# Second-layer-norm tail of the last 128 rows: full-width row sums, square-and-accumulate variance and a square-root-based scale

A Trainium2 kernel in Tile, reviewed for correctness before it was run.

## The reference

~~~python
import math
import jax, jax.numpy as jnp
from jax import lax
import numpy as np
D_MODEL = 1024
BATCH = 1
SEQ = 256
DEPTH = 1
N_HEADS = 8
HEAD_DIM = 64
ATTN_WIDTH = N_HEADS * HEAD_DIM
MOBA_BLOCK = 256
MOBA_TOPK = 3
Q_CHUNK = 64
ROPE_THETA = 500000.0
ROT_DIM = HEAD_DIM // 4
CONV_GROUPS = 8
CONV_WIDTH = 512
CONV_K = 3
D_FF = 2816
FFN_CONV_K = 3
GATE_WIDTH = 2 * D_MODEL
IN_WIDTH = 3 * ATTN_WIDTH + 3 * CONV_WIDTH + GATE_WIDTH
DEEPNORM_ALPHA = (2.0 * DEPTH) ** 0.25
DEEPNORM_BETA = (8.0 * DEPTH) ** -0.25
LN_EPS = 1e-5
kernel_name = "hybrid_moba_shortconv_convffn_deepnorm"
def layer_norm(x, g, b):
    xf = x.astype(jnp.float32)
    mu = jnp.mean(xf, axis=-1, keepdims=True)
    var = jnp.mean(jnp.square(xf - mu), axis=-1, keepdims=True)
    y = (xf - mu) * lax.rsqrt(var + LN_EPS) * g.astype(jnp.float32) + b.astype(jnp.float32)
    return y.astype(x.dtype)
def causal_dwconv(x, w):
    k = w.shape[0]
    return lax.conv_general_dilated(
        x, w[:, None, :].astype(x.dtype), window_strides=(1,), padding=[(k - 1, 0)],
        dimension_numbers=("NWC", "WIO", "NWC"), feature_group_count=x.shape[-1])
def rope_tables(positions, dtype):
    inv_freq = ROPE_THETA ** (-jnp.arange(0, ROT_DIM, 2, dtype=jnp.float32) / ROT_DIM)
    ang = positions.astype(jnp.float32)[..., None] * inv_freq
    return jnp.cos(ang)[:, :, None, :].astype(dtype), jnp.sin(ang)[:, :, None, :].astype(dtype)
def apply_partial_rope(x, cos, sin):
    xr, xp = x[..., :ROT_DIM], x[..., ROT_DIM:]
    x1, x2 = xr[..., :ROT_DIM // 2], xr[..., ROT_DIM // 2:]
    rot = jnp.concatenate([x1 * cos - x2 * sin, x2 * cos + x1 * sin], axis=-1)
    return jnp.concatenate([rot, xp], axis=-1)
def moba_attention(q, k, v):
    bsz, s, h, dh = q.shape
    nb = -(-s // MOBA_BLOCK)
    s_pad = nb * MOBA_BLOCK
    pad = ((0, 0), (0, s_pad - s), (0, 0), (0, 0))
    k_blk = jnp.pad(k, pad).reshape(bsz, nb, MOBA_BLOCK, h, dh).transpose(0, 3, 1, 2, 4)
    v_blk = jnp.pad(v, pad).reshape(bsz, nb, MOBA_BLOCK, h, dh).transpose(0, 3, 1, 2, 4)
    k_mean = jnp.mean(k_blk.astype(jnp.float32), axis=3)
    topk = min(MOBA_TOPK, nb)
    scale = 1.0 / math.sqrt(dh)
    nqc = s // Q_CHUNK
    q_c = q.reshape(bsz, nqc, Q_CHUNK, h, dh).transpose(0, 1, 3, 2, 4).reshape(bsz * nqc, h, Q_CHUNK, dh)
    b_idx = jnp.repeat(jnp.arange(bsz, dtype=jnp.int32), nqc)
    c_idx = jnp.tile(jnp.arange(nqc, dtype=jnp.int32), bsz)
    head_ix = jnp.arange(h)[:, None, None]
    blk_ids = jnp.arange(nb, dtype=jnp.int32)
    in_blk = jnp.arange(MOBA_BLOCK, dtype=jnp.int32)
    in_chunk = jnp.arange(Q_CHUNK, dtype=jnp.int32)
    def chunk_body(args):
        qc, b, c = args
        kb, vb, km = k_blk[b], v_blk[b], k_mean[b]
        q_pos = c * Q_CHUNK + in_chunk
        own = (c * Q_CHUNK) // MOBA_BLOCK
        s_blk = jnp.einsum("hqd,hnd->hqn", qc.astype(jnp.float32), km)
        s_blk = jnp.where((blk_ids < own)[None, None, :], s_blk, -jnp.inf)
        _, sel = lax.top_k(s_blk, topk)
        valid = sel < own
        k_sel = kb[head_ix, sel]
        v_sel = vb[head_ix, sel]
        s_sel = jnp.einsum("hqd,hqjtd->hqjt", qc, k_sel, preferred_element_type=jnp.float32) * scale
        s_sel = jnp.where(valid[..., None], s_sel, -jnp.inf).reshape(h, Q_CHUNK, topk * MOBA_BLOCK)
        k_own = lax.dynamic_index_in_dim(kb, own, axis=1, keepdims=False)
        v_own = lax.dynamic_index_in_dim(vb, own, axis=1, keepdims=False)
        s_own = jnp.einsum("hqd,htd->hqt", qc, k_own, preferred_element_type=jnp.float32) * scale
        key_pos = own * MOBA_BLOCK + in_blk
        s_own = jnp.where(key_pos[None, None, :] <= q_pos[None, :, None], s_own, -jnp.inf)
        p = jax.nn.softmax(jnp.concatenate([s_sel, s_own], axis=-1), axis=-1).astype(v.dtype)
        p_sel = p[..., :topk * MOBA_BLOCK].reshape(h, Q_CHUNK, topk, MOBA_BLOCK)
        p_own = p[..., topk * MOBA_BLOCK:]
        return (jnp.einsum("hqjt,hqjtd->hqd", p_sel, v_sel)
                + jnp.einsum("hqt,htd->hqd", p_own, v_own))
    o = lax.map(chunk_body, (q_c, b_idx, c_idx))
    return o.reshape(bsz, nqc, h, Q_CHUNK, dh).transpose(0, 1, 3, 2, 4).reshape(bsz, s, h * dh)
def setup_inputs(seed: int = 0) -> dict:
    key = jax.random.key(seed)
    ks = jax.random.split(key, 16)
    f32 = jnp.float32
    nrm = lambda k, shape, s: jax.random.normal(k, shape, f32) * s
    return {
        "x": jax.random.normal(ks[0], (BATCH, SEQ, D_MODEL), f32),
        "positions": jnp.broadcast_to(jnp.arange(SEQ, dtype=jnp.int32), (BATCH, SEQ)),
        "w_in": nrm(ks[1], (DEPTH, D_MODEL, IN_WIDTH), D_MODEL ** -0.5),
        "b_gate": nrm(ks[2], (DEPTH, GATE_WIDTH), 0.1),
        "w_attn_out": nrm(ks[3], (DEPTH, ATTN_WIDTH, D_MODEL), ATTN_WIDTH ** -0.5),
        "conv_w_mix": nrm(ks[4], (DEPTH, CONV_K, CONV_WIDTH), CONV_K ** -0.5),
        "w_conv_out": nrm(ks[5], (DEPTH, CONV_WIDTH, D_MODEL), CONV_WIDTH ** -0.5),
        "w_o": nrm(ks[6], (DEPTH, D_MODEL, D_MODEL), DEEPNORM_BETA * D_MODEL ** -0.5),
        "ln1_g": 1.0 + nrm(ks[7], (DEPTH, D_MODEL), 0.02),
        "ln1_b": nrm(ks[8], (DEPTH, D_MODEL), 0.02),
        "w_up": nrm(ks[9], (DEPTH, D_MODEL, 2 * D_FF), D_MODEL ** -0.5),
        "conv_w_ffn": nrm(ks[10], (DEPTH, FFN_CONV_K, 2 * D_FF), FFN_CONV_K ** -0.5),
        "w_down": nrm(ks[11], (DEPTH, D_FF, D_MODEL), DEEPNORM_BETA * D_FF ** -0.5),
        "ln2_g": 1.0 + nrm(ks[12], (DEPTH, D_MODEL), 0.02),
        "ln2_b": nrm(ks[13], (DEPTH, D_MODEL), 0.02),
    }
def reference(x, positions, w_in, b_gate, w_attn_out, conv_w_mix, w_conv_out, w_o,
              ln1_g, ln1_b, w_up, conv_w_ffn, w_down, ln2_g, ln2_b):
    bsz, s, _ = x.shape
    cos, sin = rope_tables(positions, x.dtype)
    a = ATTN_WIDTH
    c = CONV_WIDTH
    for l in range(DEPTH):
        proj = x @ w_in[l]
        q = proj[..., 0:a].reshape(bsz, s, N_HEADS, HEAD_DIM)
        k = proj[..., a:2 * a].reshape(bsz, s, N_HEADS, HEAD_DIM)
        v = proj[..., 2 * a:3 * a].reshape(bsz, s, N_HEADS, HEAD_DIM)
        off = 3 * a
        gate_b = proj[..., off:off + c]
        gate_c = proj[..., off + c:off + 2 * c]
        h_in = proj[..., off + 2 * c:off + 3 * c]
        gates = jax.nn.sigmoid(proj[..., off + 3 * c:] + b_gate[l])
        g_att, g_cnv = gates[..., :D_MODEL], gates[..., D_MODEL:]
        q = apply_partial_rope(q, cos, sin)
        k = apply_partial_rope(k, cos, sin)
        y_att = moba_attention(q, k, v) @ w_attn_out[l]
        y_cnv = (gate_b * causal_dwconv(gate_c * h_in, conv_w_mix[l])) @ w_conv_out[l]
        mix = (g_att * y_att + g_cnv * y_cnv) @ w_o[l]
        x = layer_norm(DEEPNORM_ALPHA * x + mix, ln1_g[l], ln1_b[l])
        u = causal_dwconv(x @ w_up[l], conv_w_ffn[l])
        f = (jax.nn.silu(u[..., :D_FF]) * u[..., D_FF:]) @ w_down[l]
        x = layer_norm(DEEPNORM_ALPHA * x + f, ln2_g[l], ln2_b[l])
    return x
_drawn_inputs = setup_inputs
def setup_inputs(seed=0):
    import zlib
    import numpy as np
    out = dict(_drawn_inputs(seed))
    spreads = {}
    factors = {'b_gate': 5.188, 'ln1_g': 2.749, 'ln1_b': 2.867, 'ln2_g': 2.891, 'ln2_b': 2.747}
    for name, (base, spread) in spreads.items():
        noise = np.random.default_rng([zlib.crc32(name.encode()), seed]).standard_normal(out[name].shape)
        drawn = base * np.exp(spread * noise) if base else spread * noise
        out[name] = __import__('jax').numpy.asarray(drawn.astype(out[name].dtype))
    for name, factor in factors.items():
        out[name] = (out[name] * factor).astype(out[name].dtype)
    return out
~~~

## The kernel before

This version passed the check below.

Parts that the change does not touch are left out, as marked.

~~~python
import math
from contextlib import ExitStack
import concourse.bass as bass
import concourse.tile as tile
from concourse import mybir
from concourse._compat import with_exitstack
F32 = mybir.dt.float32
F32R = mybir.dt.float32r
BF16 = mybir.dt.bfloat16
I32 = mybir.dt.int32
AF = mybir.ActivationFunctionType
ALU = mybir.AluOpType
P = 128
S = 256
D = 1024
KT = D // P
H = 8
HD = 64
AW = 512
CW = 512
DFF = 2816
NP = DFF // P
ALPHA = 2.0 ** 0.25
EPS = 1e-5
SCALE = 1.0 / math.sqrt(HD)
NEG = -1e30
INV_FREQ = [1.0, 0.1939227432012558, 0.03760603070259094, 0.007292664609849453,
            0.0014142135623842478, 0.00027424818836152554, 5.318295734468848e-05,
            1.0313385246263351e-05]
TWO_PI = 6.283185307179586
PI_LO = 3.1415925
MAGIC = 12582912.0
def two_pi_parts(n, bits):
    parts, rest = [], TWO_PI
    for _ in range(n):
        e = math.floor(math.log2(rest))
        q = 2.0 ** (e - bits + 1)
        c = math.floor(rest / q) * q
        parts.append(c)
        rest -= c
    parts.append(rest)
    return parts
CHUNK = 2048
PIECES = {0: (0, 768, 1280, 1792), 1: (0, 768, 1792)}
OFF_B, OFF_C, OFF_H, OFF_G = 3 * AW, 3 * AW + CW, 3 * AW + 2 * CW, 3 * AW + 3 * CW
TAIL = 8
LAST = 4
def plan():
    chunks, units, first = [], [], {}
    def chunk(*us):
        c, off = len(chunks), 0
        chunks.append([])
        for k, n, blocks in us:
            chunks[c].append(len(units))
            units.append((c, off, k, n, blocks))
            off += k * n
        assert off <= CHUNK
# ... lines 58 to 83 left out
    for half in range(2):
        chunk(*[(2, 512, [("w_up", k, k + 1, c, c + 256) for k in (4 * half + 2 * u, 4 * half + 2 * u + 1)
                          for c in (0, DFF)]) for u in range(2)])
    for c in range(1, NP // 2):
        mark(("ug", c))
        cols("w_up", c * 256)
        mark(("uv", c))
        cols("w_up", DFF + c * 256)
        d = c - 1
        if 0 <= 2 * d < NP - TAIL:
            mark(("dn", d))
            rows("w_dn", 2 * d)
    for d in range((NP - TAIL) // 2, NP // 2):
        if ("dn", d) not in first:
            mark(("dn", d))
            rows("w_dn", 2 * d)
    return chunks, units, first
def transfers(chunks, units):
    out, at = [], 0
    for c, us in enumerate(chunks):
        end = units[us[-1]][1] + units[us[-1]][2] * units[us[-1]][3]
        cuts = PIECES.get(c, (0, end))
        assert cuts[-1] == end
        out.append([])
        for a, b in zip(cuts, cuts[1:]):
            out[c].append((a, b, at))
            at += P * (b - a)
    return out
@with_exitstack
def layer_kernel(ctx: ExitStack, tc: tile.TileContext, x, wpack, cpack, ln1_g, ln1_b, ln2_g, ln2_b, out):
    nc = tc.nc
    cst = ctx.enter_context(tc.tile_pool(name="cst", bufs=1))
    big = ctx.enter_context(tc.tile_pool(name="big", bufs=1))
    wp = ctx.enter_context(tc.tile_pool(name="wp", bufs=1))
    tmp = ctx.enter_context(tc.tile_pool(name="tmp", bufs=1))
    psum = ctx.enter_context(tc.tile_pool(name="psum", bufs=4, space=bass.MemoryType.PSUM))
    single = ExitStack()
    ps_pool = single.enter_context(tc.tile_pool(name="ps", bufs=4, space=bass.MemoryType.PSUM))
    ctx.enter_context(tc.manual_schedule())
    def acc_bank(name):
        return psum.tile([P, 512], F32, tag="acc", name=name)
    def ps_bank(name):
        return ps_pool.tile([P, 512], F32, tag="ps", name=name)
    def scratch(shape, name, bufs=None, tag="scr"):
        return tmp.tile(shape, F32, tag=tag, name=name, bufs=bufs or 6)
    xr = big.tile([P, 2, D], F32, tag="x", name="xr")
    RAW_BUFS, HL_BUFS = 3, 9
    chunks, plan_units, U = plan()
    blocks = transfers(chunks, plan_units)
    units = [dict(chunk=c, off=off, shape=(k, n), h=None, l=None) for c, off, k, n, _ in plan_units]
    raws = []
    XR_CHUNK = 20
    def issue_dma(c):
        while len(raws) <= c and len(raws) < len(chunks):
            i = len(raws)
            t = wp.tile([P, CHUNK], F32, tag="raw", name=f"raw{i}", bufs=RAW_BUFS)
            raws.append(t)
            for a, b, off in blocks[i]:
                nc.sync.dma_start(t[:, a:b], wpack[off:off + P * (b - a)].rearrange("(p n) -> p n", p=P))
            if i == XR_CHUNK:
                nc.sync.dma_start(xr, x[0].rearrange("(t p) d -> p t d", p=P))
    LAST_UNITS = [U[("dn", i // 2)] + i % 2 for i in range(NP - LAST, NP)]
    rowsum = cst.tile([P, LAST], F32, name="rowsum")
    unread = []
    def alloc(u, part, tag):
        k, n = units[u]["shape"]
        units[u][part] = wp.tile([P, k, n], F32R, tag=tag, name=f"{tag}{u}", bufs=HL_BUFS)
    def split_start(u):
        issue_dma(units[u]["chunk"] + RAW_BUFS - 1)
        alloc(u, "h", "wh")
        alloc(u, "l", "wl")
    def split_h(u):
        issue_dma(units[u]["chunk"] + RAW_BUFS - 1)
        alloc(u, "h", "wh")
        nc.scalar.activation(units[u]["h"], raw_of(u), AF.Copy)
        if u in LAST_UNITS:
            j = LAST_UNITS.index(u)
            if j == 0:
                unread.append(big.tile([P, LAST, 512], F32, tag="x", name="unread"))
            nc.scalar.activation(unread[0][:, j], raw_of(u)[:, 0, 512:D], AF.Copy, accum_out=rowsum[:, j:j + 1])
    def split_l(u):
        alloc(u, "l", "wl")
        nc.vector.tensor_tensor(units[u]["l"], raw_of(u), units[u]["h"].bitcast(F32), op=ALU.subtract)
    def raw_of(u):
        un = units[u]
        k, n = un["shape"]
        return raws[un["chunk"]][:, un["off"]:un["off"] + k * n].rearrange("p (k n) -> p k n", k=k)
    def split_part(u, k0, k1, eng=None):
        un = units[u]
        hl_split(un["h"][:, k0:k1], un["l"][:, k0:k1], raw_of(u)[:, k0:k1], eng)
    def split(u, eng=None):
        if u < len(units) and units[u]["h"] is None:
            split_start(u)
            split_part(u, 0, units[u]["shape"][0], eng)
        elif u < len(units) and units[u]["l"] is None:
            split_l(u)
    def low(l, src, h):
        nc.vector.tensor_tensor(l, src, h.bitcast(F32), op=ALU.subtract)
    def hl_split(h, l, src, eng=None):
        nc.scalar.activation(h, src, AF.Copy)
        (eng or nc.vector).tensor_tensor(l, src, h.bitcast(F32), op=ALU.subtract)
    ident = cst.tile([P, P], F32, name="ident")
    nc.gpsimd.memset(ident, 0.0)
    nc.gpsimd.affine_select(out=ident, in_=ident, compare_op=ALU.not_equal, fill=1.0, base=0,
                            pattern=[[-1, P]], channel_multiplier=1)
    issue_dma(1)
    warm = ps_bank("warm")
    def warm_up(n):
        some = nc.const_aps.tensor(1.0, (P, P), BF16)
        for i in range(n):
            nc.tensor.matmul(warm[:, 0:P], some, some, start=True, stop=True)
    warm_up(33)
    mask = cst.tile([P, 384], F32, name="mask")
    for c in range(3):
        nc.gpsimd.memset(mask[:, c * P:(c + 1) * P], 0.0)
    nc.gpsimd.affine_select(out=mask[:, 256:384], in_=mask[:, 256:384], compare_op=ALU.is_ge, fill=NEG, base=0,
                            pattern=[[-1, P]], channel_multiplier=1)
    nc.gpsimd.affine_select(out=mask[:, 0:128], in_=mask[:, 0:128], compare_op=ALU.is_ge, fill=NEG, base=0,
                            pattern=[[-1, P]], channel_multiplier=1)
    MASK = [mask[:, 0:128], mask[:, 128:384]]
    PCOL = [slice(0, 128), slice(128, 384)]
    neghalf = cst.tile([P, 1], F32, name="neghalf")
    nc.gpsimd.memset(neghalf, -0.5)
    neghalf2 = cst.tile([P, 1], F32, name="neghalf2")
    ones32 = cst.tile([P, 2], F32, name="ones32")
    nc.gpsimd.memset(ones32, 1.0)
    ones = cst.tile([P, 2], F32R, name="ones")
    invf = cst.tile([P, 8], F32, name="invf")
    for i, f in enumerate(INV_FREQ):
        nc.gpsimd.memset(invf[:, i:i + 1], f)
    consts = cst.tile([P, 162], F32, name="consts")
    nc.sync.dma_start(consts, cpack)
    posi = consts[:, 160:162].bitcast(I32)
    xT = big.tile([P, KT, 2, S], F32R, tag="xT", name="xT")
# ... lines 218 to 224 left out
    cs = cst.tile([P, 2, 2, 8], F32, name="cs")
    RT = {}
    def rope_tables(part):
# ... lines 228 to 231 left out
        if part == 1:
            n, r = RT["n"], RT["r"]
            for c in parts[1:]:
                nc.vector.scalar_tensor_tensor(r, n, -c, r, op0=ALU.mult, op1=ALU.add)
            nc.vector.tensor_scalar(r[:, 0], r[:, 0], math.pi / 2, None, op0=ALU.add)
            nc.vector.tensor_scalar(r, r, PI_LO, -PI_LO, op0=ALU.min, op1=ALU.max)
            return
        posf = cst.tile([P, 2], F32, name="posf")
        nc.vector.tensor_copy(posf, posi)
        ang = cst.tile([P, 2, 8], F32, name="ang")
        nc.vector.tensor_tensor(ang, posf[:, :, None].to_broadcast([P, 2, 8]),
                                invf[:, None, :].to_broadcast([P, 2, 8]), op=ALU.mult)
        n = RT["n"] = cst.tile([P, 2, 2, 8], F32, name="nrev")
        r = RT["r"] = cst.tile([P, 2, 2, 8], F32, name="rrem")
        for f, ph in ((0, 0.25), (1, 0.0)):
            nc.vector.tensor_scalar(n[:, f], ang, 1.0 / TWO_PI, ph, op0=ALU.mult, op1=ALU.add)
        nc.vector.tensor_scalar(n, n, MAGIC, MAGIC, op0=ALU.add, op1=ALU.subtract)
        for f in range(2):
            nc.vector.scalar_tensor_tensor(r[:, f], n[:, f], -parts[0], ang, op0=ALU.mult, op1=ALU.add)
    def mm3(o, ah, al, bh, bl, start, stop):
        nc.tensor.matmul(o, ah, bh, start=start, stop=False)
        nc.tensor.matmul(o, ah, bl, start=False, stop=False)
        nc.tensor.matmul(o, al, bh, start=False, stop=stop)
    def unit_rows(u, k0, banks, ah, al, first, last, ts=(0, 1)):
        un = units[u]
        nk = un["shape"][0]
        for t in ts:
            for k in range(nk):
                mm3(banks[t], ah[:, k0 + k, t * P:(t + 1) * P], al[:, k0 + k, t * P:(t + 1) * P],
                    un["h"][:, k, :], un["l"][:, k, :], first and k == 0, last and k == nk - 1)
    def cols_wide(u, bank, b, n0=0):
        un = units[u]
        for k in range(un["h"].shape[1]):
            nc.tensor.matmul(bank, un["h"][:, k, n0:n0 + P], b[:, k].rearrange("p a s -> p (a s)"), start=k == 0, stop=False)
    def cols_narrow(u, bank, b, n0=0):
        un = units[u]
        nk = un["l"].shape[1]
        for k in range(nk):
            nc.tensor.matmul(bank[:, 0:S], un["l"][:, k, n0:n0 + P], b[:, k, 0], start=False, stop=k == nk - 1)
    def cols_pair(u, second, banks, b):
        cols_wide(u, banks[-1], b)
# ... lines 273 to 275 left out
    LA = 4
    qk = big.tile([P, 2, 2, AW], F32, tag="rows", name="qk")
    qkT = big.tile([P, 2, KT, S], F32R, tag="b16", name="qkT")
    vpt = big.tile([P, 3584], F32R, tag="c16", name="vpt")
    vp = vpt[:, 0:2048].rearrange("p (t g n) -> p t g n", t=2, g=4)
    PT = vpt[:, 2048:3584].rearrange("p (a j n) -> p a j n", a=2, j=2)
    aT = big.tile([P, 4, 2, S], F32R, tag="d8", name="aT")
    yT = big.tile([P, 4, 2, S], F32R, tag="e8", name="yT")
    def rope(t):
        xv = qk[:, t].rearrange("p a (h d) -> p (a h) d", d=HD)[:, :, 0:16].rearrange("p h (i f) -> p h i f", i=2)
        a = scratch([P, 16, 2, 8], f"ra{t}")
        b = scratch([P, 16, 2, 8], f"rb{t}")
        co = cs[:, 0, t][:, None, None, :].to_broadcast([P, 16, 2, 8])
        si = cs[:, 1, t][:, None, None, :].to_broadcast([P, 16, 2, 8])
        nc.vector.tensor_tensor(a, xv, co, op=ALU.mult)
        nc.vector.tensor_tensor(b, xv, si, op=ALU.mult)
        nc.vector.tensor_tensor(xv[:, :, 0, :], a[:, :, 0, :], b[:, :, 1, :], op=ALU.subtract)
        nc.vector.tensor_tensor(xv[:, :, 1, :], a[:, :, 1, :], b[:, :, 0, :], op=ALU.add)
    def qk_transpose(g2):
        b = ps_bank(f"qkt{g2}")
# ... lines 296 to 301 left out
    QB = {}
    def qk_h(g2):
        nc.scalar.activation(qkT[:, 0, 2 * g2:2 * g2 + 2, :], QB[g2], AF.Copy)
    def qk_l(g2):
        low(qkT[:, 1, 2 * g2:2 * g2 + 2, :], QB[g2], qkT[:, 0, 2 * g2:2 * g2 + 2, :])
    SB, SM, PR = {}, {}, {}
    def scores(ps):
        for p in ps:
            SB[p] = [ps_bank(f"s{p}_{j}") for j in range(2)]
        for t in range(2):
            n = (t + 1) * P
            for p in ps:
                for a, b in ((0, slice(0, 2)), (1, 0)) if t == 0 else ((0, 0), (0, 1), (1, 0)):
                    for j in range(2):
                        hs = slice(j * HD, (j + 1) * HD)
                        o = SB[p][j][:, t * 256:t * 256 + n]
                        if t == 0 and a == 0:
# ... lines 319 to 321 left out
    def masks_low(p):
        SM["lo", p] = scratch([P, 2, P], f"lo{p}", tag="fc", bufs=4)
        for j in range(2):
            nc.scalar.activation(SM["lo", p][:, j], SB[p][j][:, 128:256], AF.Copy)
        nc.gpsimd.tensor_tensor(SM["lo", p], SM["lo", p], MASK[0][:, None, :].to_broadcast([P, 2, P]), op=ALU.add)
    def masked(p):
        st = tmp.tile([P, 16], F32, tag="st", name=f"st{p}", bufs=4)
        if p == 2:
            SM["late"] = big.tile([P, 2, 2, 384], F32, tag="rows", name="sm23")
        sm = scratch([P, 2, 384], f"sm{p}", tag="pr", bufs=2) if p < 2 else SM["late"][:, p - 2]
        for t in (1, 0):
            for j in range(2):
                nc.vector.tensor_tensor_reduce(
                    out=sm[:, j, PCOL[t]], in0=SB[p][j][:, t * 256:t * 256 + P * (t + 1)],
                    in1=MASK[1] if t else SM["lo", p][:, j], scale=SCALE,
                    scalar=-3.0e38, op0=ALU.add, op1=ALU.max, accum_out=st[:, 2 * t + j:2 * t + j + 1])
        nc.vector.tensor_scalar(st[:, 4:8], st[:, 0:4], -1.0, None, op0=ALU.mult)
        SM[p] = (sm, st)
    def exps(p):
        sm, st = SM[p]
        for t in range(2):
            for j in range(2):
                i = 2 * t + j
                nc.scalar.activation(sm[:, j, PCOL[t]], sm[:, j, PCOL[t]], AF.Exp, bias=st[:, 4 + i:5 + i],
                                     accum_out=st[:, 8 + i:9 + i])
        PR[p] = (sm, st)
    def normalize(p):
        pr, st = PR[p]
        nc.vector.reciprocal(st[:, 12:16], st[:, 8:12])
        for t in range(2):
            for j in range(2):
                i = 2 * t + j
                nc.vector.tensor_scalar(pr[:, j, PCOL[t]], pr[:, j, PCOL[t]], st[:, 12 + i:13 + i], None, op0=ALU.mult)
    def probs_T(p):
        pr = PR[p][0]
# ... lines 357 to 362 left out
    def probs_h(p, j):
        nc.scalar.activation(PT[:, 0, j], PR[p, j][:, 0:384], AF.Copy)
    def probs_l(p, j):
        low(PT[:, 1, j], PR[p, j][:, 0:384], PT[:, 0, j])
    def attend(p):
        PR[p, "o"] = [ps_bank(f"av{p}_{j}") for j in range(2)]
        for j in range(2):
            b = PR[p, "o"][j]
            js = slice(j * P, (j + 1) * P)
            nc.tensor.matmul(b, vp[:, 0, p, js], PT[:, :, j, 128:384], start=True, stop=False)
            nc.tensor.matmul(b.rearrange("p (a q) -> p a q", a=2)[:, :, 128:256], vp[:, 1, p, js], PT[:, :, j, 0:128],
                             start=False, stop=True)
    def attend_out(p):
        c = PR[p, "c"] = scratch([P, 2, S], f"ac{p}")
        for j in range(2):
            b, hs, ls = PR[p, "o"][j], slice(j * HD, (j + 1) * HD), slice((1 - j) * HD, (2 - j) * HD)
# ... lines 379 to 396 left out
    SPLIT_LAST = U["up0"]
    def slot(u, products=None):
        if products:
            products()
# ... lines 401 to 499 left out
    CB = {}
# ... lines 501 to 540 left out
    GB = {}
    gates = None
    def gate_sum_act(j):
        g = GB["s", j] = scratch([P, S], f"gs{j}", tag="gs", bufs=3)
        nc.scalar.activation(g, GB[j][:, S:2 * S], AF.Copy)
    def gate_sum_dve(j):
        g = GB["s", j]
        nc.vector.tensor_tensor(g, GB.pop(j)[:, 0:S], g, op=ALU.add)
    def gate(j):
        nc.scalar.activation(gates[:, j % 8, j // 8, :], GB.pop(("s", j)), AF.Sigmoid, bias=bias_gate(j))
    for j in reversed(range(16)):
        u = U[("g", 0)] + j
# ... lines 553 to 555 left out
    def two_units(u, names):
        banks = []
        for e in range(2):
            banks.append(acc_bank(names[e]))
            slot(u + e, lambda: cols_pair(u + e, e == 1, banks, xT))
        return banks
# ... lines 562 to 564 left out
    for j in range(0, 16, 2):
        if j == 2:
            gates = big.tile([P, 8, 2, S], F32, tag="b16", name="gates")
        GB[j], GB[j + 1] = two_units(U[("g", 0)] + j, [f"g{j + e}" for e in range(2)])
    mT = big.tile([P, 2, KT, S], F32R, tag="c16", name="mT")
    single.close()
    pairs = ctx.enter_context(tc.tile_pool(name="pairs", bufs=2, space=bass.MemoryType.PSUM))
    def ps_pair(name):
        return pairs.tile([P, 2, 512], F32, tag="pair", name=name)
    M = {}
    def mix_act(i):
        t = M["t", i] = scratch([P, 2, S], f"m{i}")
        nc.scalar.activation(t, M[i][:, :, S:2 * S], AF.Copy)
    def mix_sum(i):
        t = M["t", i]
        nc.vector.tensor_tensor(t, M.pop(i)[:, :, 0:S], t, op=ALU.add)
    def mix_dve(i):
        t = M["t", i]
        nc.vector.tensor_tensor(t, gates[:, i], t, op=ALU.mult)
        nc.gpsimd.tensor_tensor(t[:, 0], t[:, 0], t[:, 1], op=ALU.add)
    def mix_h(i):
        nc.scalar.activation(mT[:, 0, i, :], M["t", i][:, 0], AF.Copy)
    def mix_l(i):
        low(mT[:, 1, i, :], M.pop(("t", i))[:, 0], mT[:, 0, i, :])
    Y0 = U[("ao", 0)]
    def mixed(i):
# ... lines 591 to 593 left out
        if i == 0:
            for part in parts:
                cols_wide(*part)
                cols_narrow(*part)
        else:
            for f in (cols_wide, cols_narrow):
                for part in parts:
                    f(*part)
    for i in range(8):
        at(Y0 + i + 1, "act", mix_act, i)
        at(Y0 + i + 1, "first" if i else "dve", mix_sum, i)
        at(Y0 + i + 1, "dve", mix_dve, i)
    for i in range(8):
# ... lines 607 to 610 left out
    ln1 = big.tile([P, 2, D], F32, tag="d8", name="ln1")
    for i, g in enumerate((ln1_g, ln1_b)):
        nc.gpsimd.dma_start(ln1[:, i, :], bass.AP(tensor=g.tensor, offset=g.offset, ap=[[0, P], [1, D]]))
    def norm_stats(r, stats, pieces):
        mv = tmp.tile([P, 4], F32, tag="mv", name="mv", bufs=4)
        nc.vector.bn_aggr(mv[:, 0:2], stats[:, 0:pieces, :])
        nc.gpsimd.tensor_tensor(mv[:, 3:4], mv[:, 1:2], neghalf, op=ALU.pow)
        return mv
    def norm_apply(o, r, mv, g, b):
        nc.vector.scalar_tensor_tensor(o, r, mv[:, 0:1], g, op0=ALU.subtract, op1=ALU.mult)
        nc.vector.scalar_tensor_tensor(o, o, mv[:, 3:4], b, op0=ALU.mult, op1=ALU.add)
    x1 = big.tile([P, 2, D], F32, tag="rows", name="x1")
    x1T = big.tile([P, KT, 2, S], F32R, tag="xT", name="x1T")
    def with_eps(stats):
        nc.vector.tensor_scalar(stats[:, 0, 2:3], stats[:, 0, 2:3], EPS * D, None, op0=ALU.add)
    def residual(t, nh, bank, res, r, stats, piece, c0, c1):
        nc.vector.scalar_tensor_tensor(r[:, c0:c1], res[:, t, c0:c1], ALPHA, bank[:, c0 - nh * 512:c1 - nh * 512],
                                       op0=ALU.mult, op1=ALU.add)
        nc.vector.bn_stats(stats[:, piece, :], r[:, c0:c1])
        if piece == 0:
            with_eps(stats)
    def norm1(t, r, stats):
        mv = norm_stats(r, stats, 2)
        for c in range(2):
            cc = slice(c * 512, (c + 1) * 512)
            norm_apply(x1[:, t, cc], r[:, cc], mv, ln1[:, 0, cc], ln1[:, 1, cc])
    def wo_rows(k, t, banks, nhs=(0, 1)):
        un = units[U["wo"] + k]
        for nh in nhs:
            mm3(banks[nh], mT[:, 0, k, t * P:(t + 1) * P], mT[:, 1, k, t * P:(t + 1) * P],
                un["h"][:, 0, nh * 512:(nh + 1) * 512], un["l"][:, 0, nh * 512:(nh + 1) * 512], k == 0, k == 7)
    r1 = [xr[:, t] for t in range(2)]
    st1 = [tmp.tile([P, 4, 6], F32, tag="stats", name=f"stats{t}", bufs=2) for t in range(2)]
    banks = [acc_bank(f"o0{nh}") for nh in range(2)]
    for k in range(8):
        slot(U["wo"] + k, lambda: wo_rows(k, 0, banks))
    for nh in range(2):
        residual(0, nh, banks[nh], xr, r1[0], st1[0], nh, nh * 512, nh * 512 + 512)
    norm1(0, r1[0], st1[0])
    nc.scalar.activation(neghalf2, neghalf, AF.Silu)
    nc.scalar.activation(ones, ones32, AF.Copy)
    banks = [acc_bank(f"o1{nh}") for nh in range(2)]
    for k in range(4):
        wo_rows(k, 1, banks)
# ... lines 655 to 658 left out
    def x1_transpose(t, cs=(0, 1)):
        for c in cs:
            b = acc_bank(f"x1t{t}{c}")
            for j in range(4):
                nc.tensor.transpose(b[:, j * P:(j + 1) * P], x1[:, t, (4 * c + j) * P:(4 * c + j + 1) * P], ident)
            hl_split(x1T[:, 4 * c:4 * c + 4, 0, t * P:(t + 1) * P], x1T[:, 4 * c:4 * c + 4, 1, t * P:(t + 1) * P],
                     b.rearrange("p (j t) -> p j t", j=4))
    ln2 = big.tile([P, 2, D], F32, tag="e8", name="ln2")
    for i, g in enumerate((ln2_g, ln2_b)):
        nc.gpsimd.dma_start(ln2[:, i, :], bass.AP(tensor=g.tensor, offset=g.offset, ap=[[0, P], [1, D]]))
    FT = {}
    PB = {}
    def f_tile(i):
        g = i // 8
        if g not in FT:
            FT[g] = big.tile([P, 8, 2, S], F32R, tag=("b16", "c16", "b16")[g], name=f"f{g}")
        return FT[g][:, i % 8]
    def ffn0_act(i):
        PB["b", i] = scratch([P, 2, S], f"fb{i}")
        nc.scalar.activation(PB["b", i], PB[i][:, :, S:2 * S], AF.Copy)
    def ffn0_dve(i):
        both = PB.pop(("b", i))
        nc.vector.tensor_tensor(both, PB[i][:, :, 0:S], both, op=ALU.add)
        PB[i] = both.rearrange("p a t -> p (a t)")
    def ffn1_act(i):
        PB["c", i] = [scratch([P, S], f"fc{i}_{a}", tag="fc", bufs=4) for a in range(2)]
        for a, j in ((0, i), (1, NP + i)):
            nc.scalar.activation(PB["c", i][a], PB[i][:, a * S:(a + 1) * S], AF.Copy, scale=w_ffn(2, j))
    def ffn1_dve(i):
        pb = PB[i]
        for a, j in ((0, i), (1, NP + i)):
            c = PB["c", i][a]
            nc.vector.scalar_tensor_tensor(c[:, 1:S], pb[:, a * S:a * S + S - 1], w_ffn(1, j), c[:, 1:S],
                                           op0=ALU.mult, op1=ALU.add)
            nc.vector.scalar_tensor_tensor(c[:, 2:S], pb[:, a * S:a * S + S - 2], w_ffn(0, j), c[:, 2:S],
                                           op0=ALU.mult, op1=ALU.add)
    def ffn2_act(i):
        PB["s", i] = scratch([P, S], f"fs{i}")
        nc.scalar.activation(PB["s", i], PB["c", i][0], AF.Silu)
    def ffn2_dve(i):
        PB["f", i] = scratch([P, S], f"ff{i}")
        nc.vector.tensor_tensor(PB["f", i], PB.pop(("s", i)), PB.pop(("c", i))[1], op=ALU.mult)
    def ffn3_act(i):
        nc.scalar.activation(f_tile(i)[:, 0, :], PB["f", i], AF.Copy)
    def ffn3_dve(i):
        ft = f_tile(i)
        nc.vector.tensor_tensor(ft[:, 1, :], PB.pop(("f", i)), ft[:, 0, :].bitcast(F32), op=ALU.subtract)
    FFN = ((ffn0_act, ffn0_dve), (ffn1_act, ffn1_dve), (ffn2_act, ffn2_dve), (ffn3_act, ffn3_dve))
# ... lines 707 to 714 left out
    def up0_rows(t):
        bank = acc_bank("up0_1") if t else ps_pair("up0_0")[:, 0]
        for c in range(4):
            if t == 0 and c == 3:
                x1_transpose(1, (0,))
            unit_rows(u0 + c, 2 * c, {t: bank}, x1T[:, :, 0], x1T[:, :, 1], c == 0, c == 3, ts=(t,))
        rr = scratch([P, 512], f"up0r_{t}")
        rows[t] = rr
        return bank, rr
    b0, r0 = up0_rows(0)
    x1_transpose(1, (1,))
    nc.scalar.activation(r0, b0, AF.Copy)
    for v in range(4, 8):
        split(u0 + v)
    b1, r1 = up0_rows(1)
    nc.scalar.activation(r1, b1, AF.Copy)
    for i in range(2):
        PB[i] = acc_bank(f"pb{i}")
    def up0_T(i):
        for a in range(2):
            for t in range(2):
                nc.tensor.transpose(PB[i][:, a * S + t * P:a * S + (t + 1) * P],
                                    rows[t][:, a * 256 + i * P:a * 256 + (i + 1) * P], ident)
    dacc = [[acc_bank(f"d{t}{nh}") for nh in range(2)] for t in range(2)]
    def down(i, ts=(0, 1), nhs=(0, 1)):
        un = units[U[("dn", i // 2)] + i % 2]
        ft = f_tile(i)
        for t in ts:
            for nh in nhs:
                mm3(dacc[t][nh], ft[:, 0, t * P:(t + 1) * P], ft[:, 1, t * P:(t + 1) * P],
                    un["h"][:, 0, nh * 512:(nh + 1) * 512], un["l"][:, 0, nh * 512:(nh + 1) * 512],
                    i == 0, i == (NP - 1 if t == 0 else NP - LAST - 1 if nh else NP - TAIL - 1))
    def down_on(i, bank, c0, c1):
        un = units[U[("dn", i // 2)] + i % 2]
        ft = f_tile(i)
        for a, w in ((0, "h"), (0, "l"), (1, "h")):
            nc.tensor.matmul(bank, ft[:, a, P:2 * P], un[w][:, 0, c0:c1], start=False, stop=a == 1 and i == NP - 1,
                             skip_group_check=True)
    pending = []
    def take(n):
        out = []
        for stage, i in list(pending):
            if len(out) < n and i not in [p for _, p in out]:
                out.append((stage, i))
                pending.remove((stage, i))
        return out
    seq = []
    for c in range(1, NP // 2):
        for e in range(2):
            i = 2 * c + e
            seq.append(("g", i, U[("ug", c)] + e))
            seq.append(("v", i, U[("uv", c)] + e))
            d = i - 3
            if 0 <= d < NP - TAIL:
                seq.append(("d", d, U[("dn", d // 2)] + d % 2))
    for d in range(NP - TAIL, NP):
        seq.append(("t", d, U[("dn", d // 2)] + d % 2))
    done = {"h": u0 + 8 - seq[0][2], "l": u0 + 8 - seq[0][2]}
    def slot(k, stages):
        for st, i in stages:
            FFN[st][0](i)
        la = LA if k < 20 else LA + 1
        while done["h"] < min(len(seq), k + la + 2):
            split_h(seq[done["h"]][2])
            done["h"] += 1
        while done["l"] < min(len(seq), k + la + 1):
            split_l(seq[done["l"]][2])
            done["l"] += 1
        for st, i in stages:
            FFN[st][1](i)
    tail_from = next(k for k, s in enumerate(seq) if s[0] == "t")
    for k, (kind, i, u) in enumerate(seq[:tail_from]):
        if kind == "g":
            pair, first_unit = ps_pair(f"pb{i}"), u
            cols_wide(u, pair[:, 0], x1T)
        elif kind == "v":
            cols_wide(u, pair[:, 1], x1T)
            cols_narrow(first_unit, pair[:, 0], x1T)
            cols_narrow(u, pair[:, 1], x1T)
            PB[i] = pair
        else:
            down(i)
        if k == 0:
            up0_T(0)
            up0_T(1)
            pending.extend([(st, p) for p in range(2) for st in (1, 2, 3)])
        stages = take(2 if k > 11 or len(pending) > 6 else 1)
        if kind == "v":
            stages.insert(0, (0, i))
            pending.extend([(st, i) for st in (1, 2, 3)])
        slot(k, stages)
    for k in range(TAIL):
        down(NP - TAIL + k, (0,))
        slot(tail_from + k, take(2))
    assert not pending
    sums = tmp.tile([P, 8], F32, tag="sums", name="sums", bufs=1)
    def seed(c, o, bank, cc):
        nc.vector.scalar_tensor_tensor(o, x1[:, 1, cc], ALPHA, bank, op0=ALU.mult, op1=ALU.add,
                                       accum_out=sums[:, c:c + 1] if c else None)
    cols3 = (slice(0, 512), slice(512, 768), slice(768, D))
    seed(0, dacc[1][0], dacc[1][0], cols3[0])
    for i in range(NP - TAIL, NP - LAST):
        down(i, (1,), (1,))
    pairs = [ps_pair(f"e{c}") for c in range(2)]
    tail_banks = (dacc[1][0], *(pair[:, 0, 0:256] for pair in pairs))
    fs = big.tile([P, LAST, 2, P], F32, tag="d8", name="fs")
    for j in range(LAST):
        nc.scalar.activation(fs[:, j], f_tile(NP - LAST + j)[:, :, P:2 * P].bitcast(F32), AF.Copy, scale=rowsum[:, j:j + 1])
    def fs_add(a, b):
        nc.gpsimd.tensor_tensor(a, a, b, op=ALU.add)
    for j in range(2):
        fs_add(fs[:, j], fs[:, j + 2])
    fs_add(fs[:, 0], fs[:, 1])
    fs_add(fs[:, 0, 0], fs[:, 0, 1])
    fsr = big.tile([P, 2, P], F32R, tag="xT", name="fsr")
    r0 = x1[:, 0]
    stats = tmp.tile([P, 4, 6], F32, tag="stats", name="rstats", bufs=2)
    for nh in range(2):
        residual(0, nh, dacc[0][nh], x1, r0, stats, nh, nh * 512, nh * 512 + 512)
    mv = norm_stats(r0, stats, 2)
    for c in (1, 2):
        seed(c, tail_banks[c], dacc[1][1][:, 256 * c - 256:256 * c], cols3[c])
    hl_split(fsr[:, 0], fsr[:, 1], fs[:, 0, 0])
    nc.vector.tensor_tensor(sums[:, 3:4], sums[:, 1:2], sums[:, 2:3], op=ALU.add)
    for c in range(2):
        cc = slice(c * 512, (c + 1) * 512)
        norm_apply(r0[:, cc], r0[:, cc], mv, ln2[:, 0, cc], ln2[:, 1, cc])
        nc.sync.dma_start(out[0, 0:P, cc], r0[:, cc])
    mean = acc_bank("mean")
    for i in range(NP - TAIL, NP):
        down_on(i, tail_banks[0], 0, 512)
        if i == NP - 2:
            for part_hl in range(2):
                nc.tensor.matmul(mean[:, 0:2], fsr[:, part_hl], ones, start=part_hl == 0, stop=part_hl == 1)
    for c in (1, 2):
        for i in range(NP - LAST, NP):
            down_on(i, tail_banks[c], cols3[c].start, cols3[c].stop)
    nc.vector.tensor_scalar(sums[:, 5:6], mean[:, 0:1], sums[:, 3:4], -1.0 / D, op0=ALU.add, op1=ALU.mult)
    res = wp.tile([P, CHUNK], F32, tag="raw", name="res", bufs=RAW_BUFS)
    stats = tmp.tile([P, 4, 6], F32, tag="stats", name="rstats1", bufs=2)
    mv = tmp.tile([P, 4], F32, tag="mv", name="mv", bufs=4)
    def scaled(c):
        nc.vector.scalar_tensor_tensor(res[:, cols3[c]], tail_banks[c], sums[:, 4:5], ln2[:, 0, cols3[c]],
                                       op0=ALU.add, op1=ALU.mult)
    for piece, bank in enumerate((tail_banks[0][:, 0:256], tail_banks[0][:, 256:512], *tail_banks[1:])):
        nc.vector.bn_stats(stats[:, piece, :], bank)
        if piece == 1:
            nc.vector.bn_aggr(mv[:, 0:2], stats[:, 0:2, :])
            nc.vector.tensor_scalar(sums[:, 4:5], mv[:, 0:1], -512.0 / D, sums[:, 5:6], op0=ALU.mult, op1=ALU.add)
            with_eps(stats)
        if piece in (1, 2):
            scaled(piece - 1)
    nc.vector.bn_aggr(mv[:, 0:2], stats)
    nc.gpsimd.tensor_tensor(mv[:, 3:4], mv[:, 1:2], neghalf, op=ALU.pow)
    scaled(2)
    for cc, queue in ((slice(0, 640), nc.sync), (slice(640, D), nc.scalar)):
        nc.vector.scalar_tensor_tensor(res[:, cc], res[:, cc], mv[:, 3:4], ln2[:, 1, cc], op0=ALU.mult, op1=ALU.add)
        queue.dma_start(out[0, P:2 * P, cc], res[:, cc])
_INS = ['x', 'ln1_g', 'ln1_b', 'ln2_g', 'ln2_b']
def packed(inputs):
    import numpy as np
    f = {k: np.asarray(v) for k, v in inputs.items()}
    mats = dict(xT=f["x"][0].T, w_in=f["w_in"][0], ao=f["w_attn_out"][0], co=f["w_conv_out"][0], w_o=f["w_o"][0],
                w_up=f["w_up"][0], w_dn=f["w_down"][0])
    chunks, units, _ = plan()
    rows = np.zeros((len(chunks), P, CHUNK), np.float32)
    for c, off, k, n, blocks in units:
        for w, k0, k1, c0, c1 in blocks:
            m = (k1 - k0) * (c1 - c0)
            rows[c, :, off:off + m] = mats[w][k0 * P:k1 * P, c0:c1].reshape(k1 - k0, P, c1 - c0).transpose(1, 0, 2).reshape(P, m)
            off += m
    wpack = np.concatenate([rows[c, :, a:b].ravel() for c, cuts in enumerate(transfers(chunks, units)) for a, b, _ in cuts])
    cpack = np.concatenate([f["conv_w_ffn"][0].reshape(3, 2 * NP, P).transpose(2, 0, 1).reshape(P, 6 * NP),
                            f["b_gate"][0].reshape(16, P).T,
                            f["conv_w_mix"][0].reshape(3, 4, P).transpose(2, 0, 1).reshape(P, 12),
                            f["positions"][0].astype(np.int32).reshape(2, P).T.copy().view(np.float32)], axis=1)
    return dict(wpack=wpack, cpack=np.ascontiguousarray(cpack))
def kernel(**inputs):
    import numpy as np
    import concourse.bacc as bacc
    from concourse.bass_utils import run_bass_kernel_spmd
    nc = bacc.Bacc("TRN2", target_bir_lowering=False, num_devices=1)
    arrays, aps = {}, {}
    for name, a in {**{n: np.ascontiguousarray(inputs[n]) for n in _INS}, **packed(inputs)}.items():
        arrays[f"in_{name}"] = a
        aps[name] = nc.dram_tensor(f"in_{name}", a.shape, mybir.dt.from_np(a.dtype), kind="ExternalInput").ap()
    o = nc.dram_tensor("out_0", (1, S, D), F32, kind="ExternalOutput").ap()
# ... lines 902 to 906 left out
~~~

## The change

The end of the kernel for tokens 128 to 255 should take less time after the last matmul. The row mean now comes wholly from the seeds' accumulators plus a matmul on row sums of the last four w_down tiles, so it is known before the last accumulation ends. ScalarE then takes the variance with `AF.Square` and `accum_out` as each bank finishes, while VectorE centres the data and multiplies it by twice the gain. A ScalarE square root, refined by one Newton step whose factor of two sits in `twice_g`, replaces the bn_stats chain and the GpSimd power.

~~~diff
--- before.py
+++ after.py
@@ -158,10 +158,10 @@
         nc.scalar.activation(units[u]["h"], raw_of(u), AF.Copy)
         if u in LAST_UNITS:
             j = LAST_UNITS.index(u)
             if j == 0:
-                unread.append(big.tile([P, LAST, 512], F32, tag="x", name="unread"))
-            nc.scalar.activation(unread[0][:, j], raw_of(u)[:, 0, 512:D], AF.Copy, accum_out=rowsum[:, j:j + 1])
+                unread.append(big.tile([P, 2, D], F32, tag="x", name="unread"))
+            nc.scalar.activation(unread[0][:, j % 2], raw_of(u)[:, 0, :], AF.Copy, accum_out=rowsum[:, j:j + 1])
     def split_l(u):
         alloc(u, "l", "wl")
         nc.vector.tensor_tensor(units[u]["l"], raw_of(u), units[u]["h"].bitcast(F32), op=ALU.subtract)
     def raw_of(u):
@@ -742,9 +742,9 @@
         for t in ts:
             for nh in nhs:
                 mm3(dacc[t][nh], ft[:, 0, t * P:(t + 1) * P], ft[:, 1, t * P:(t + 1) * P],
                     un["h"][:, 0, nh * 512:(nh + 1) * 512], un["l"][:, 0, nh * 512:(nh + 1) * 512],
-                    i == 0, i == (NP - 1 if t == 0 else NP - LAST - 1 if nh else NP - TAIL - 1))
+                    i == 0, i == (NP - LAST - 1 if t else NP - 1))
     def down_on(i, bank, c0, c1):
         un = units[U[("dn", i // 2)] + i % 2]
         ft = f_tile(i)
         for a, w in ((0, "h"), (0, "l"), (1, "h")):
@@ -806,16 +806,15 @@
     for k in range(TAIL):
         down(NP - TAIL + k, (0,))
         slot(tail_from + k, take(2))
     assert not pending
-    sums = tmp.tile([P, 8], F32, tag="sums", name="sums", bufs=1)
+    sums = tmp.tile([P, 16], F32, tag="sums", name="sums", bufs=1)
     def seed(c, o, bank, cc):
-        nc.vector.scalar_tensor_tensor(o, x1[:, 1, cc], ALPHA, bank, op0=ALU.mult, op1=ALU.add,
-                                       accum_out=sums[:, c:c + 1] if c else None)
+        nc.vector.scalar_tensor_tensor(o, x1[:, 1, cc], ALPHA, bank, op0=ALU.mult, op1=ALU.add, accum_out=sums[:, c:c + 1])
     cols3 = (slice(0, 512), slice(512, 768), slice(768, D))
-    seed(0, dacc[1][0], dacc[1][0], cols3[0])
-    for i in range(NP - TAIL, NP - LAST):
-        down(i, (1,), (1,))
+    for nh in range(2):
+        for i in range(NP - TAIL, NP - LAST):
+            down(i, (1,), (nh,))
     pairs = [ps_pair(f"e{c}") for c in range(2)]
     tail_banks = (dacc[1][0], *(pair[:, 0, 0:256] for pair in pairs))
     fs = big.tile([P, LAST, 2, P], F32, tag="d8", name="fs")
     for j in range(LAST):
@@ -831,45 +830,46 @@
     stats = tmp.tile([P, 4, 6], F32, tag="stats", name="rstats", bufs=2)
     for nh in range(2):
         residual(0, nh, dacc[0][nh], x1, r0, stats, nh, nh * 512, nh * 512 + 512)
     mv = norm_stats(r0, stats, 2)
+    seed(0, tail_banks[0], dacc[1][0], cols3[0])
+    norm_apply(r0[:, 0:512], r0[:, 0:512], mv, ln2[:, 0, 0:512], ln2[:, 1, 0:512])
+    nc.sync.dma_start(out[0, 0:P, 0:512], r0[:, 0:512])
     for c in (1, 2):
         seed(c, tail_banks[c], dacc[1][1][:, 256 * c - 256:256 * c], cols3[c])
     hl_split(fsr[:, 0], fsr[:, 1], fs[:, 0, 0])
-    nc.vector.tensor_tensor(sums[:, 3:4], sums[:, 1:2], sums[:, 2:3], op=ALU.add)
-    for c in range(2):
-        cc = slice(c * 512, (c + 1) * 512)
-        norm_apply(r0[:, cc], r0[:, cc], mv, ln2[:, 0, cc], ln2[:, 1, cc])
-        nc.sync.dma_start(out[0, 0:P, cc], r0[:, cc])
+    nc.vector.scalar_tensor_tensor(sums[:, 3:4], sums[:, 0:1], sums[:, 1:2], sums[:, 2:3], op0=ALU.add, op1=ALU.add)
+    norm_apply(r0[:, 512:D], r0[:, 512:D], mv, ln2[:, 0, 512:D], ln2[:, 1, 512:D])
+    nc.sync.dma_start(out[0, 0:P, 512:D], r0[:, 512:D])
+    twice_g = unread[0][:, 0]
+    nc.scalar.activation(twice_g, ln2[:, 0], AF.Copy, scale=2.0)
+    nc.scalar.activation(neghalf2, ones32[:, 0:1], AF.Sqrt)
     mean = acc_bank("mean")
-    for i in range(NP - TAIL, NP):
+    for i in range(NP - LAST, NP):
         down_on(i, tail_banks[0], 0, 512)
         if i == NP - 2:
             for part_hl in range(2):
                 nc.tensor.matmul(mean[:, 0:2], fsr[:, part_hl], ones, start=part_hl == 0, stop=part_hl == 1)
+    for c, f in ((4, -1.0 / D), (5, -1.0 / (32 * D))):
+        nc.vector.tensor_scalar(sums[:, c:c + 1], mean[:, 0:1], sums[:, 3:4], f, op0=ALU.add, op1=ALU.mult)
     for c in (1, 2):
         for i in range(NP - LAST, NP):
             down_on(i, tail_banks[c], cols3[c].start, cols3[c].stop)
-    nc.vector.tensor_scalar(sums[:, 5:6], mean[:, 0:1], sums[:, 3:4], -1.0 / D, op0=ALU.add, op1=ALU.mult)
     res = wp.tile([P, CHUNK], F32, tag="raw", name="res", bufs=RAW_BUFS)
-    stats = tmp.tile([P, 4, 6], F32, tag="stats", name="rstats1", bufs=2)
-    mv = tmp.tile([P, 4], F32, tag="mv", name="mv", bufs=4)
-    def scaled(c):
-        nc.vector.scalar_tensor_tensor(res[:, cols3[c]], tail_banks[c], sums[:, 4:5], ln2[:, 0, cols3[c]],
-                                       op0=ALU.add, op1=ALU.mult)
-    for piece, bank in enumerate((tail_banks[0][:, 0:256], tail_banks[0][:, 256:512], *tail_banks[1:])):
-        nc.vector.bn_stats(stats[:, piece, :], bank)
-        if piece == 1:
-            nc.vector.bn_aggr(mv[:, 0:2], stats[:, 0:2, :])
-            nc.vector.tensor_scalar(sums[:, 4:5], mv[:, 0:1], -512.0 / D, sums[:, 5:6], op0=ALU.mult, op1=ALU.add)
-            with_eps(stats)
-        if piece in (1, 2):
-            scaled(piece - 1)
-    nc.vector.bn_aggr(mv[:, 0:2], stats)
-    nc.gpsimd.tensor_tensor(mv[:, 3:4], mv[:, 1:2], neghalf, op=ALU.pow)
-    scaled(2)
+    square = scratch([P, 512], "square")
+    for c, cc in enumerate(cols3):
+        nc.scalar.activation(square[:, 0:cc.stop - cc.start], tail_banks[c], AF.Square, bias=sums[:, 5:6],
+                             scale=1.0 / 32, accum_out=sums[:, 6 + c:7 + c])
+        nc.vector.scalar_tensor_tensor(res[:, cc], tail_banks[c], sums[:, 4:5], twice_g[:, cc], op0=ALU.add, op1=ALU.mult)
+        if c == 1:
+            nc.vector.tensor_scalar(sums[:, 9:10], sums[:, 6:7], sums[:, 7:8], EPS, op0=ALU.add, op1=ALU.add)
+    y = sums[:, 10:11]
+    nc.scalar.activation(y, sums[:, 8:9], AF.Sqrt, bias=sums[:, 9:10])
+    nc.vector.tensor_tensor(sums[:, 11:12], sums[:, 8:9], sums[:, 9:10], op=ALU.add)
+    nc.vector.scalar_tensor_tensor(sums[:, 12:13], y, y, sums[:, 11:12], op0=ALU.mult, op1=ALU.add)
+    nc.vector.reciprocal(sums[:, 13:14], sums[:, 12:13])
     for cc, queue in ((slice(0, 640), nc.sync), (slice(640, D), nc.scalar)):
-        nc.vector.scalar_tensor_tensor(res[:, cc], res[:, cc], mv[:, 3:4], ln2[:, 1, cc], op0=ALU.mult, op1=ALU.add)
+        nc.vector.scalar_tensor_tensor(res[:, cc], res[:, cc], sums[:, 13:14], ln2[:, 1, cc], op0=ALU.mult, op1=ALU.add)
         queue.dma_start(out[0, P:2 * P, cc], res[:, cc])
 _INS = ['x', 'ln1_g', 'ln1_b', 'ln2_g', 'ln2_b']
 def packed(inputs):
     import numpy as np
~~~

## The check

The check is the build for the chip, then a run in the instruction-level simulator with its race detector on. The run must end, and the outputs must be finite and agree with the reference within bounds. The ways it can end:

A. it passes
B. a data race: two accesses to the same memory (SBUF, PSUM or DRAM) that nothing orders, a PSUM bank conflict among them
C. a semaphore race: a wait that different increments can meet, or an increment or clear that is not ordered with a wait and can change what the wait sees
D. deadlock or hang: instructions wait on each other for ever, whether the build finds the cycle, the simulator stops, or the run times out
E. NaN or inf turns up in an output or on the way
F. wrong values: finite, but they differ from the reference by more than the check allows
G. a read of memory that was never written or still holds another tile's data, or an access out of bounds
H. the build refuses the kernel: no space, an operand or instruction that the hardware rules do not allow, or a check of the builder such as low-precision accumulation
I. the chip stops the program with an error

## The review, before the run

**Matmul coverage.** NP=22, TAIL=8, LAST=4. `dacc[1][*]` takes tiles 0–13 in the main loop. The nested `down(i, (1,), (nh,))` adds 14–17, and `down_on` adds 18–21 on all three tail banks. The new stop expression gives 17 for t=1 and 21 for t=0. Nothing is missed or added twice.

**PSUM.** `seed(0)` rewrites `dacc[1][0]` in place after tile 17. The later `start=False` matmuls accumulate because earlier matmuls set the bits of all 512 columns. The e0/e1 banks are seeded as before, over columns that the earlier `cols_wide` wrote. `mean` is a fifth "acc" tile, and d00 and d01 were last read by `residual`, which stands earlier, so it has a slot. ScalarE and VectorE now both read each tail bank with no data dependence. Tile serialises two engines' accesses to one bank of one tile, and `masks_low`/`masked` already had that pattern.

**SBUF reuse.** `unread` stays at 2048 floats, and `[:, j % 2]` is rewritten only by ScalarE. `twice_g` overwrites half 0 after all four row sums, and no later tile has tag "x". `square` fits the 512-float "scr" slot. The eight wh/wl tiles still needed fit in nine buffers. `sums` grows by 32 bytes, and every column read (0–13) is written first. `res` reuses "raw" as before.

**Order and cycles.** VectorE does the t=0 residual, seed 0, seeds 1–2, the fsr split, then `sums[3]`. GpSimd's fs additions depend only on ScalarE. TensorE needs seed 0 and then fsr, both issued earlier. No cycle appears, and Tile makes every semaphore.

**Mean.** `rowsum` now covers 1024 columns. `sums[3]` adds all three seed sums, and the ones-matmul supplies tiles 18–21. Columns 4 and 5 become −mean and −mean/32. Correct.

**Variance.** Square(x/32 − mean/32), summed, is Σ(x−mean)²/1024. `sums[9]` is the first two parts plus EPS, and `sums[8]` is the third. Write v = var + EPS. Then `y` = √v and `sums[11]` = v. Correct.

**Scale: the place that deserves the least trust.** The Newton step for the root is (y + v/y)/2 = (y² + v)/(2y), so the inverse deviation must be 2y/(y² + v). The code has:

`nc.vector.scalar_tensor_tensor(sums[:, 12:13], y, y, sums[:, 11:12], op0=ALU.mult, op1=ALU.add)`

followed by `nc.vector.reciprocal(sums[:, 13:14], sums[:, 12:13])`. So `sums[13]` = 1/(y² + v) ≈ 1/(2v). `res` holds (x−mean)·2g, and the final instruction multiplies by `sums[:, 13:14]` and adds the bias. The result is (x−mean)·g/v + b, where g/√v is required.

A search for the missing factor y finds none. `twice_g` is only 2·ln2_g, `sums[4]` is only −mean, and `y` is read only in the `sums[12]` line. A later multiplication by y would repair it.

The factor does not vanish by chance. ln1_g is about 2.75, so ALPHA·x1 has variance near 1.41·7.6 ≈ 10.7. The FFN branch adds roughly 9, so v is around 20 and √v around 4.5. Rows 128–255 come out with their normalised part about 4.5 times too small. The values stay finite: v is positive, and the reciprocal is of about 40. Rows 0–127 still use `norm_stats` with the −0.5 power and stay right.

**Operands.** Pointer scalar plus immediate in `tensor_scalar`, `accum_out` on `scalar_tensor_tensor`, and pointer bias on activation were all in use before. Each VectorE instruction has at most one PSUM tensor input. Nothing here should stop the build.

Chances: A 2%, B 2%, C 0.5%, D 1%, E 0.5%, F 91%, G 1%, H 1.5%, I 0.5%.

Forecast: F

## The result

The version gave wrong values.

~~~text
output 0 (1, 256, 1024): relative error 5.489e-01 (under 2e-2 is asked for); farthest at (0, 188, 367): 3.1482551097869873 for 14.050528526306152
~~~

## Why

The fault is in the last steps that turn the variance of rows 128 to 255 into a scale. Write v for variance plus EPS. `sums[:, 9:10]` holds the first two partial sums plus EPS and `sums[:, 8:9]` the third, so `nc.scalar.activation(y, sums[:, 8:9], AF.Sqrt, bias=sums[:, 9:10])` gives y ≈ √v, and `sums[:, 11:12]` is v.

The next line is `nc.vector.scalar_tensor_tensor(sums[:, 12:13], y, y, sums[:, 11:12], op0=ALU.mult, op1=ALU.add)`. It computes y·y + v, which is about 2v. `nc.vector.reciprocal(sums[:, 13:14], sums[:, 12:13])` then gives about 1/(2v).

A Newton step for the root is (y² + v)/(2y). Its inverse is 2y/(y² + v). The 2 is supplied by `twice_g`, but no line supplies the y in the numerator: `y` is read only as the two factors of the product in the `sums[:, 12:13]` line. `res` holds (x − mean)·2g when the final loop multiplies it by `sums[:, 13:14]`, so the output is (x − mean)·g/v + b. The reference asks for (x − mean)·g/√v + b. The normalised part is too small by a factor √v. The earlier version multiplied by `mv[:, 3:4]`, the variance raised to −0.5, and had no such gap.

Both numbers in the message fit this. The farthest point is in row 188, which lies in the second tile of rows. Reading the message as the kernel's value for the reference's, 14.0505 / 3.1483 is about 4.46. ln2_b has a standard deviation of 0.02 × 2.747, about 0.055, so the bias hardly moves that ratio. Hence √v is about 4.46 and v about 19.9 for that row.

Suppose the relative error is a ratio of root-mean-square norms, which is not printed. If the second half of the rows is scaled by 1/4.46 and the first half is right, the error is about √0.5 × (1 − 1/4.46) = 0.549. The tool reports 5.489e-01. Had all 256 rows been scaled this way, the figure would be about 0.776, so rows 0 to 127 appear sound.

The accuracy of the ScalarE root is not the cause: even an exact y makes these lines give 1/(2v). The Trainium skill's page "ScalarE: Activation LUTs" reports a measured error of at most 58 ULP for sqrt on [1, 2), a range that does not hold v here but an error nowhere near a factor of 4.46.

No repair is shown. One that the code supports is one more instruction after the reciprocal, using forms already in the kernel: `nc.vector.tensor_tensor(sums[:, 13:14], sums[:, 13:14], y, op=ALU.mult)`. The scale then becomes y/(y² + v), and with `twice_g` the product is 2g·y/(y² + v) ≈ g/√v. This would cure the arithmetic, not silence the check. Not run.

By the arithmetic of the code, the other changes do not cause this: the full-width `rowsum`, the moved `seed(0, ...)`, the new stop expression, the `AF.Square` accumulation and `twice_g`.

The evidence does not settle whether the repaired version would pass. An error of the size of the bound would be hidden under this one. The message also gives only one element and one norm.

## On a chip

A chip would give the same wrong rows, since the instructions themselves compute 1/(y² + v) where 2y/(y² + v) is meant in combination with `twice_g`, and nothing in this arithmetic, which stays finite, would raise an error. This rests on the kernel's code.

## The review in hindsight

The review was right, in letter and cause. The deciding step was to write down the inverse it needed, "2y/(y² + v)", and set it against the line's own result: "So `sums[13]` = 1/(y² + v) ≈ 1/(2v)." It then searched every other factor for the missing y (`twice_g`, `sums[4]`, the uses of `y`) and closed each one, so the fault could not be a factor folded in elsewhere.

It also asked whether the missing factor could be near 1, and put √v at "around 4.5". The message gives 4.46. One link in that estimate, "The FFN branch adds roughly 9", was stated without a derivation. The forecast did not depend on it, because ALPHA·x1 alone, at about 10.7, already puts √v well above 1.

The claim that rows 0 to 127 stay right agrees with the relative error of 0.549, given the norm assumed above.

## What to carry to other kernels

When a normalisation is rewritten with a root, a Newton step and a reciprocal, write the closed form of the last scalar and count the powers of the variance: the scale must go as v to the −1/2. If a constant such as 2 is folded into another operand, check that every other factor of the formula has a line too. In a failure of this kind, the ratio of the reported pair and the share of rows affected can be set against the predicted factor; here the ratio gave about 4.46, and that factor on half the rows reproduces the reported error under the norm assumed above.
